# A change to a kernel

A Trainium2 kernel in raw Bass. Each change is traced through the code before it is run; then its result is given, and at the end why.

## The inputs

From the reference program:

~~~python
D_MODEL = 2048
BATCH = 1
SEQ = 256
DEPTH = 1
GLA_HEADS = 4
GLA_DK = (D_MODEL // 2) // GLA_HEADS
GLA_DV = D_MODEL // GLA_HEADS
GLA_GATE_RANK = 16
GLA_GATE_NORMALIZER = 16.0
GLA_CHUNK = 64
MLA_HEADS = 16
MLA_Q_RANK = D_MODEL // 4
MLA_KV_RANK = 512
MLA_NOPE = 128
MLA_ROPE = 64
MLA_V = 128
ROPE_THETA = 10000.0
Q_BLOCK = 128
FFN_HIDDEN = ((8 * D_MODEL // 3 + 255) // 256) * 256
NORM_EPS = 1e-6
N_MOD = 6
IN_WIDTHS = (GLA_HEADS * GLA_DK, GLA_HEADS * GLA_DK, GLA_HEADS * GLA_DV, GLA_HEADS * GLA_DV,
             GLA_GATE_RANK, MLA_Q_RANK, MLA_KV_RANK, MLA_ROPE, D_MODEL, D_MODEL)
IN_TOTAL = sum(IN_WIDTHS)
DEPTH_2 = 2
MEM_LEN = 256
HEAD_DIM = 128
MIX_W = D_MODEL
MEM_HEADS = 4
MEM_W = MEM_HEADS * HEAD_DIM
POOL_W = MIX_W - MEM_W
POOL_WINDOWS = (2, 4, 8, 16)
POOL_GROUPS = len(POOL_WINDOWS)
POOL_GC = POOL_W // POOL_GROUPS
NSA_W = MIX_W - MEM_W
NSA_HEADS = NSA_W // HEAD_DIM
NSA_KV_HEADS = 4
NSA_GROUP = NSA_HEADS // NSA_KV_HEADS
CMP_LEN = 32
def setup_inputs(seed=0):
    out = dict(first_inputs(seed))
    for name, value in second_inputs(seed + 1).items():
        if name != "x":
            out[name + "_2"] = value
    return out
def setup_inputs(seed=0):
    import zlib
    import numpy as np
    out = dict(_drawn_inputs(seed))
    spreads = {}
    factors = {'norm_mix_g': 8.0,
     'gla_onorm_g': 8.0,
     'mla_q_norm_g': 8.0,
     'mla_kv_norm_g': 8.0,
     'norm_ffn_g': 8.0,
     'mem_norm_g_2': 8.0,
     'a_pool_scale_2': 2.737,
     'kv_norm_g_2': 8.0,
     'cmp_pe_2': 4.339}
    for name, (base, spread) in spreads.items():
        noise = np.random.default_rng([zlib.crc32(name.encode()), seed]).standard_normal(out[name].shape)
        drawn = base * np.exp(spread * noise) if base else spread * noise
        out[name] = __import__('jax').numpy.asarray(drawn.astype(out[name].dtype))
    for name, factor in factors.items():
        out[name] = (out[name] * factor).astype(out[name].dtype)
    return out
~~~

## The kernel

This version passes the check below. Parts that the changes do not touch are left out, as marked.

~~~python
import math
from contextlib import ExitStack
import numpy as np
import concourse.bass as bass
from concourse import mybir
F32 = mybir.dt.float32
F32R = mybir.dt.float32r
I32 = mybir.dt.int32
ALU = mybir.AluOpType
ACT = mybir.ActivationFunctionType
AX = mybir.AxisListType
P = 128
S = 256
TT = S // P
D = 2048
DC = D // P
NT = 512
BLK = NT // P
# ... lines 19 to 21 left out
MLA_H, NOPE, ROPE, QR, KVR = 16, 128, 64, 512, 512
HALF_H = MLA_H // 2
FFN = 5632
FFN_PARTS = (6, 5)
MEM_H, HD = 4, 128
POOL_W, POOL_G, POOL_GC = 1536, 4, 384
NSA_H, NSA_G = 12, 4
CMP_LEN, CMP_STRIDE, CMP_HID = 32, 16, 256
NCMP = (S - CMP_LEN) // CMP_STRIDE + 1
# ... lines 31 to 50 left out
GLA_SLOTS = LEVELS + 1
# ... lines 52 to 65 left out
        at, w = CONST[name]
# ... lines 67 to 99 left out
    def __init__(self, name, tiles, kp, kc=4, width=NT, split=True, mode="T", dmas=1, rider=False):
        self.name, self.tiles, self.kp, self.kc, self.width = name, tiles, kp, kc, width
        self.split, self.mode, self.dmas, self.rider = split, mode, dmas, rider
# ... lines 103 to 106 left out
        self.body, self.turns = (b, tiles // b) if tiles % b == 0 and (b * kp) % 4 == 0 and mode != "A" else (tiles, 1)
# ... lines 108 to 135 left out
G = {}
# ... lines 137 to 155 left out
    _g.p1, _g.t1 = _p, _t
# ... lines 157 to 159 left out
    G[_g.name] = _g
# ... lines 161 to 195 left out
class Steps:
    def __init__(self, eng, sem):
        self.eng, self.sem, self.n = eng, sem, 0
    def wait(self, ins):
        self.n += 1
        ins.then_inc(self.sem, 1)
        self.eng.wait_ge(self.sem, self.n)
def program(nc, A, out):
    with ExitStack() as ctx:
# ... lines 205 to 208 left out
        KB = 1024
        RAW, WHI, WLO, XB, HB, OB, BIG, SMALL = (k * KB for k in (0, 32, 48, 64, 80, 112, 144, 192))
        def at(name, off, shape, dt=F32):
            return nc.alloc_sbuf_tensor_at(name, shape, dt, offset=base + off)
# ... lines 213 to 218 left out
        o_hi = at("o_hi", OB, [P, DC, S], F32R)
        o_lo = at("o_lo", OB + 16 * KB, [P, DC, S], F32R)
# ... lines 221 to 243 left out
        gate_b = at("gate_b", BIG, [P, DC, S])
        cq = at("cq", OB, [P, BLK, S])
        ckv = at("ckv", OB + 4 * KB, [P, BLK, S])
        cq_hi = at("cq_hi", BIG + 32 * KB, [P, BLK, S], F32R)
        cq_lo = at("cq_lo", BIG + 36 * KB, [P, BLK, S], F32R)
        ckv_hi = at("ckv_hi", BIG + 40 * KB, [P, BLK, S], F32R)
        ckv_lo = at("ckv_lo", BIG + 44 * KB, [P, BLK, S], F32R)
        mla_q = at("mla_q", HB, [P, HALF_H, S])
# ... lines 252 to 257 stand in the diff
        o_tmp = at("o_tmp", OB, [P, 2, BLK * S])
        h_tmp = at("h_tmp", HB, [P, BLK * S])
        sw_hi = at("sw_hi", BIG, [P, 24, S], F32R)
        sw_lo = at("sw_lo", BIG + 24 * KB, [P, 24, S], F32R)
        u_t = at("u_t", BIG, [P, 12, S])
        pool_hi = at("pool_hi", BIG + 12 * KB, [P, 12, S], F32R)
        pool_lo = at("pool_lo", BIG + 24 * KB, [P, 12, S], F32R)
        silu_z = at("silu_z", BIG + 36 * KB, [P, 12, S])
        run_a = at("run_a", OB, [P, 12, S])
        run_b = at("run_b", OB + 12 * KB, [P, 12, S])
        mem_q = at("mem_q", BIG, [P, MEM_H, S])
        mem_z = at("mem_z", BIG + 4 * KB, [P, MEM_H, S])
        pool_tmp = at("pool_tmp", BIG + 8 * KB, [P, 3 * S])
        mem_k = at("mem_k", HB + 8 * KB, [P, MEM_H, S])
        mem_v = at("mem_v", HB + 12 * KB, [P, TT, NT])
        kc = at("kc", BIG, [P, NSA_G, S])
# ... lines 274 to 278 left out
        nsa_q = at("nsa_q", BIG + 24 * KB, [P, NSA_H, S])
        z_pe = at("z_pe", OB, [P, CMP_LEN, NSA_G * NCMP])
        hidden = at("hidden", OB + 8 * KB, [P, 2, NSA_G * NCMP])
        k_cmp = at("k_cmp", OB + 16 * KB + 13 * KB, [P, NSA_G * NCMP])
        v_cmp = at("v_cmp", OB + 16 * KB + 14 * KB, [NCMP, NSA_G * HD])
        out_rows = at("out_rows", BIG, [P, TT, D])
        small = [SMALL]
        def keep(name, shape, dt=F32):
            off = small[0]
            small[0] += (4 * int(np.prod(shape[1:])) + 31) // 32 * 32
            assert base + small[0] <= nc.sbuf_usable_end, small[0]
            return at(name, off, shape, dt)
        const = keep("const", [P, CONST_W])
        cols = keep("cols", [P, VEC_W])
        mod = keep("mod", [P, 6 * DC])
        gain_eff = keep("gain_eff", [P, 2, DC])
        c_act = keep("c_act", [P, DC])
        rope_cos = keep("rope_cos", [P, S])
# ... lines 297 to 307 stand in the diff
        tile_ps = [ctx.enter_context(nc.psum_tensor(f"tile_ps{i}", [P, 1024], F32)) for i in range(2)]
        misc_ps = [ctx.enter_context(nc.psum_tensor(f"misc_ps{i}", [P, 1024], F32)) for i in range(2)]
        bank = [misc_ps[i // 2][:, (i % 2) * 512:(i % 2 + 1) * 512] for i in range(4)]
        def cst(name):
            a, w = CONST[name]
            return const[:, a:a + w]
        def vec(name, i=0, n=1):
# ... lines 315 to 321 stand in the diff
        SCRATCH, SOURCE, DEST, GAIN = {}, {}, {}, {}
        SHIFT = {"mix": mod[:, 0:DC], "ffn": mod[:, 3 * DC:4 * DC]}
        for name_, scr, src_, dst_, gain_ in (
                ("mem0", b_scr, mem_t[:], H_OUT, vec("mem_norm_g_2", 0, DC)),
                ("mem1", b_scr, mem_t[:], H_OUT, vec("mem_norm_g_2", DC, DC)),
# ... lines 327 to 342 left out
        piece_done = sem("piece_done")
# ... lines 344 to 351 left out
        ld_pos, ld_gla, ld_gk = sem("ld_pos"), sem("ld_gla"), sem("ld_gk")
# ... lines 353 to 358 left out
        tab_arg, tab_ready = sem("tab_arg"), sem("tab_ready")
# ... lines 360 to 363 left out
        at_s, at_masked, at_max, at_exp = sem("at_s"), sem("at_masked"), sem("at_max"), sem("at_exp")
        at_p, at_t, at_pt, at_o, at_fin = (sem(f"at_{n}") for n in ("p", "t", "pt", "o", "fin"))
# ... lines 366 to 381 left out
        def ffn_cols(part):
            first = sum(FFN_PARTS[:part]) * NT
            return lambda i, tb, g, q: ffn_in[:, 4 * q:4 * q + 4,
                                              bass.ds(i * (g.body // 2 * NT) + first + tb // 2 * NT + tb % 2 * FFN, NT)]
        def ffn_rows(part):
            c0 = sum(FFN_PARTS[:part]) * BLK
            def src(i, tb, g, q):
# ... lines 389 to 393 left out
        SRC = {"mem_k0": plain(mem_kv[0], 0), "mem_v0": plain(mem_kv[0], NT),
# ... lines 395 to 413 left out
        for hf in range(2):
# ... lines 415 to 437 left out
        def tile_is_done(eng, g, i, tb):
            eng.wait_ge(piece_done, g.p0 + (tb + 1) * g.kp + per(i, g.body * g.kp))
        def last_taken(eng, g, i, tb):
            t = g.t0 + tb - 1
            eng.wait_ge(taken[t % 2], t // 2 + 1 + per(i, g.body // 2))
        def ring(g, tb, q):
            return g.r0 + tb * g.slots + q * (g.slots // g.kp)
        def ring_ada(g, tb, q):
# ... lines 446 to 487 stand in the diff
        U0, FIN0 = {}, {}
        n_u = n_f = 0
        for name, us in UNITS.items():
            U0[name], FIN0[name] = n_u, n_f
            n_u += len(us)
            n_f += sum(u["last"] for u in us)
            UNITS[name] = us
        block = ctx.enter_context(nc.Block())
        @block.sync
        def _(sp):
            x_in, mem_in = A["x"][0], A["mem_2"][0]
            sp.dma_start(const[:], A["const"]).then_inc(ld_const, 16)
            n_vec = 0
            for name, (at0, w) in VECTORS.items():
                v = A[name]
# ... lines 503 to 530 left out
            def load(name):
                g = G[name]
                for i, _ in turns(sp, g):
                    for tb in range(g.body):
                        for q in range(g.kp):
# ... lines 536 to 540 left out
                            src = SRC[name](i, tb, g, q)
# ... lines 542 to 554 left out
            def mem_kv_load(i, name, after):
                sp.wait_ge(piece_done, G[after].p1)
                if i == 0:
                    sp.wait_ge(st_mkv, 64)
                sp.dma_start(mem_k[:].rearrange("p h n -> p (h n)"), mem_store[i][:, 0]).then_inc(ld_mkv, 16)
                sp.dma_start(mem_v[:].rearrange("p t n -> p (t n)"), mem_store[i][:, 1]).then_inc(ld_mkv, 16)
# ... lines 561 to 567 left out
            sp.dma_start(gla_const[:].rearrange("p a b c -> p (a b c)"), A["gla_const"]).then_inc(ld_gla, 16)
            sp.dma_start(gk_w[:], A["gla_gk_w"][0]).then_inc(ld_gk, 16)
            sp.dma_start(gk_b[:], A["gla_gk_b"]).then_inc(ld_gk, 16)
# ... lines 571 to 580 left out
            for name in ("pool_out", "nsa_kc", "nsa_vc", "nsa_ks", "nsa_vs", "nsa_kw", "nsa_vw",
                         "cmp_k1", "cmp_k2", "cmp_v1", "cmp_v2", "nsa_q", "nsa_gl", "nsa_zq", "nsa_qm", "nsa_zm"):
# ... lines 583 to 585 left out
            for tt in range(TT):
# ... lines 587 to 590 left out
            sp.wait_ge(st_mkv, 64)
        @block.gpsimd
        def _(pool):
            for i, name in enumerate(("positions", "positions_2")):
                if i:
                    all_taken(pool, G["mem_v1"])
# ... lines 597 to 604 stand in the diff
                return nc.tensor.matmul(o, l, r, start=start, stop=stop, skip_group_check=True)
            def product(name, x_hi, x_lo=None, ready=()):
                g = G[name]
                for s_, v_ in ready:
                    pe.wait_ge(s_, v_)
                for i, _ in turns(pe, g):
                    for tb in range(g.body):
# ... lines 612 to 615 left out
                        for q in range(g.kp):
# ... lines 617 to 627 left out
                            for c in range(g.kc):
                                k = q * g.kc + c
                                begin, end = k == 0, k == g.kp * g.kc - 1
                                for a, (wi, xx) in enumerate(passes):
                                    first, final = begin and a == 0, end and a == len(passes) - 1
# ... lines 633 to 649 left out
                            last.then_inc(piece_done, 1)
# ... lines 651 to 661 left out
            def norm(name):
                n = N[name]
                for j in range(n.n // 2):
# ... lines 665 to 667 left out
                    for e in range(2):
                        last = mm(bank[0][:, 0:S], ones, SCRATCH[name][0][:, j % 2, e * S:(e + 1) * S],
                                  j == 0 and e == 0, j == n.n // 2 - 1 and e == 1)
                    last.then_inc(nm_acc, 1)
            def rotate(name, rot, chunks):
                for j, t in enumerate(chunks):
                    k = ROPE0[name] + j
                    if k >= 2:
                        pe.wait_ge(rp_done, k - 1)
                    mm(bank[1 + k % 2][:, 0:t.shape[-1]], rot, t, True, True).then_inc(rp_rot, 1)
            def attention(name):
                us, u0, f0 = UNITS[name], U0[name], FIN0[name]
# ... lines 680 to 710 stand in the diff
            pe.wait_ge(ld_vec, 16 * N_VEC_DMA)
            for t in range(3):
                n = min(P, VEC_W - t * P)
                last = nc.tensor.transpose(bank[0][:, t * P:t * P + n], vec_rows[0:n, t, :], ident[0:n, 0:n])
            last.then_inc(vec_turned, 1)
            for k in range(8):
                if k % 4 == 0:
                    pe.wait_ge(ld_x if k else ld_mem, 16)
                src = x_rows if k >= 4 else mem_rows
                if k >= 2:
                    pe.wait_ge(turn_out[k % 2], k // 2)
                for c in range(4):
                    for tt in range(TT):
                        last = nc.tensor.transpose(tile_ps[k % 2][:, c * S + tt * P:c * S + (tt + 1) * P],
                                                   src[:, tt, (k % 4 * 4 + c) * P:(k % 4 * 4 + c + 1) * P], ident)
# ... lines 726 to 753 left out
            def decays(e):
                hd, tt, d = e // 4, e // 2 % 2, e % 2
# ... lines 756 to 765 left out
            def gla_scores(k):
                hd, tt = k // 2, k % 2
# ... lines 768 to 777 left out
                if tt:
                    if hd:
                        pe.wait_ge(gl_out, hd)
# ... lines 781 to 783 left out
            def gla_output(hd):
                pe.wait_ge(gl_red, 2 * hd + 2)
# ... lines 786 to 886 left out
        def _(act):
            own = Steps(act, act_step)
            f = nc.scalar.activation
            def cut(g, i, s_, p, r):
                act.wait_ge(landed[r % 4], LANDED[r] + per(i, 16 * g.body * g.slots // 4))
                if s_ >= 2:
                    act.wait_ge(piece_done, p - 1 + per(i, g.body * g.kp))
                f(w_hi[s_ % 2][:], w_raw[r % 4][:], ACT.Copy).then_inc(cut_hi, 1)
# ... lines 895 to 909 left out
            def copy_to(dst, func=ACT.Copy, scale=1.0, pre=()):
                def take(i, tb, g, ps, tk):
# ... lines 912 to 916 left out
                    src = ps[0:d.shape[0], 0:n]
                    if len(d.shape) == 3:
                        src = src.rearrange("p (a b) -> p a b", a=d.shape[1])
                    elif len(d.shape) == 4:
                        src = src.rearrange("p (a b c) -> p a b c", a=d.shape[1], b=d.shape[2])
                    f(d, src, func, scale=scale).then_inc(tk, 1)
# ... lines 923 to 927 left out
            def norm(name):
                n = N[name]
                sq = SCRATCH[name][0]
                src = SOURCE[name]
                for j in range(n.n // 2):
                    if j >= 2 or n.k:
                        act.wait_ge(nm_acc, n.a0 + j - 1 if j >= 2 else n.a0)
                    f(sq[:, j % 2, :].rearrange("p (a b) -> p a b", a=2), src(slice(2 * j, 2 * j + 2)),
                      ACT.Square).then_inc(nm_sq, 1)
                act.wait_ge(nm_var, n.k + 1)
                f(rstd[:], var[:], ACT.Sqrt).then_inc(nm_std, 1)
                if n.split:
                    tmp, hi = SCRATCH[name][1], DEST[name][0]
                    shift = SHIFT.get(name)
                    for c in range(n.n):
                        act.wait_ge(nm_t, n.c0 + c + 1)
                        f(hi[:, c, :], tmp[:, c % 2, :], ACT.Identity,
                          bias=shift[:, c:c + 1] if shift is not None else 0.0).then_inc(nm_hi, 1)
            def attention(name):
                us, u0 = UNITS[name], U0[name]
# ... lines 948 to 971 stand in the diff
                    dst = x if k >= 4 else mem_t
                    f(dst[:, k % 4 * 4:k % 4 * 4 + 4, :], tile_ps[0][:].rearrange("p (a b) -> p a b", a=4),
                      ACT.Copy).then_inc(turn_out[0], 1)
            act.wait_ge(vec_ready, 1)
            f(c_act[:], vec("c", 0, DC), ACT.Silu).then_inc(c_ready, 1)
# ... lines 977 to 980 left out
            for li in range(2):
                if li:
                    norm("mem1")
                product(f"mem_k{li}", copy_to(lambda i, tb, g, li=li: mem_k_out[:, li]))
                product(f"mem_v{li}", copy_to(lambda i, tb, g, li=li: mem_v_out[:, li]))
            norm("mix")
            stored = [(st_mkv, 64)]
            pair = lambda c0: (lambda i, tb, g: qk[:, bass.ds(per(i, 2 * g.body) + 2 * tb, 2), c0:c0 + 2, :])
# ... lines 989 to 992 left out
            for tt in range(TT):
                act.wait_ge(z_ready, tt + 1)
                la = log_a[:, tt, :]
                own.wait(f(la, misc_ps[tt][:], ACT.Abs))
                own.wait(f(la, la, ACT.Exp, scale=-1.0))
                f(la, la, ACT.Ln, bias=1.0).then_inc(z_abs, 1)
            for k in range(2 * GLA_H):
                for e in (2 * k, 2 * k + 1):
# ... lines 1001 to 1005 left out
                    f(decay[e % 2][:], misc_ps[e % 2][:].rearrange("p (a b) -> p a b", a=GLA_SLOTS),
                      ACT.Exp).then_inc(gl_ex, 1)
                if k % 2 == 0 and k:
                    hd = k // 2 - 1
                    act.wait_ge(gl_o, hd + 1)
                    f(qk[:, hd], tile_ps[1][:].rearrange("p (a b) -> p a b", a=4), ACT.Copy).then_inc(gl_out, 1)
            act.wait_ge(gl_o, GLA_H)
            f(qk[:, GLA_H - 1], tile_ps[1][:].rearrange("p (a b) -> p a b", a=4), ACT.Copy).then_inc(gl_out, 1)
            act.wait_ge(gl_out, GLA_H)
            for hd in range(GLA_H):
                norm(f"gla{hd}")
# ... lines 1017 to 1023 left out
            product("gla_wo")
            product("mla_cq", copy_to(lambda i, tb, g: cq[:, :, :], pre=[(piece_done, G["gla_wo"].p1)]))
            product("mla_ckv", copy_to(lambda i, tb, g: ckv[:, :, :]))
            product("mla_kr", copy_to(lambda i, tb, g: k_rope[:, :]))
            product("gate_b", copy_to(chunks(gate_b), ACT.Sigmoid, pre=[(taken[b], (G["gla_g"].t1 - b + 1) // 2) for b in range(2)]))
            all_taken(act, G["mla_ckv"])
# ... lines 1030 to 1036 stand in the diff
                product(f"mla_v{hf}", copy_to(lambda i, tb, g: mla_v[:, :, tb * NT:(tb + 1) * NT]))
                attention(f"mla{hf}")
            product("mla_wo")
            product("w_out")
            all_taken(act, G["w_out"])
            norm("ffn")
# ... lines 1043 to 1060 left out
            f(pool_hi[:], run_b[:], ACT.Copy).then_inc(pl_hi, 1)
# ... lines 1062 to 1084 left out
            def gate_take(i, tb, g, ps, tk):
                f(gates[:], ps[:].rearrange("p (a b) -> p a b", a=2)[:, :, 0:3 * NSA_H], ACT.Sigmoid).then_inc(tk, 1)
# ... lines 1087 to 1095 left out
            for k in (0, 2):
                act.wait_ge(turned, 8 + k + 1)
                f(out_rows[:, k // 2, 0:1024], tile_ps[0][:], ACT.Copy).then_inc(turn_out[0], 1)
        @block.vector
        def _(dve):
            v = nc.vector
            own = Steps(dve, dve_step)
# ... lines 1103 to 1124 left out
            def ada_piece(g, i, tb, q):
# ... lines 1126 to 1131 left out
                for c in range(4):
                    k = 4 * q + c
                    if k == 0:
                        ins = v.tensor_scalar(acc, w[:, c, :], c_act[:, 0:1], None, ALU.mult)
                    else:
# ... lines 1137 to 1140 left out
                        ins = v.scalar_tensor_tensor(acc, w[:, c, :], c_act[:, k:k + 1], acc, ALU.mult, ALU.add)
                    if c < 3:
                        ins.then_inc(ada_step, 1)
                    else:
                        ins.then_inc(ada_done, 1)
            def take_mod(a0, a1):
                dve.wait_ge(ada_sum, a1)
                m = slice(BLK * a0, BLK * a1)
                own.wait(v.tensor_tensor(mod[:, m], bank[3][:, m], vec("ada_b", 0, 6 * DC)[:, m], ALU.add))
            def gain(name, k, part):
                own.wait(v.scalar_tensor_tensor(gain_eff[:, k, :], mod[:, part * DC:(part + 1) * DC], 1.0,
                                                vec(name, 0, DC), ALU.add, ALU.mult))
            def step(i, tb, g, j, ins):
                ins.then_inc(tile_step, 1)
                k = STEPS[g.name]
                dve.wait_ge(tile_step, STEP0[g.name] + k * tb + j + 1 + per(i, k * g.body))
            def in_chunks(t, n=BLK):
                return t.rearrange("p (a b) -> p a b", a=n)
            def some(t, i, tb, g, n=BLK):
                return t[:, bass.ds(per(i, g.body * n) + tb * n, n), :]
            def split_to(i, tb, g, j, src, hi, lo, tk):
                step(i, tb, g, j, v.tensor_copy(hi, src))
                v.tensor_tensor(lo, src, f32(hi), ALU.subtract).then_inc(tk, 1)
            def norm(name):
                n = N[name]
                src, gain = SOURCE[name], GAIN[name]
# ... lines 1167 to 1169 left out
                v.tensor_scalar(var[:], bank[0][:, 0:S], 1.0 / (n.n * P), EPS, ALU.mult, ALU.add).then_inc(nm_var, 1)
                dve.wait_ge(nm_std, n.k + 1)
                own.wait(v.reciprocal(rstd[:], rstd[:]))
                if not n.split:
                    for c in range(n.n):
                        v.scalar_tensor_tensor(DEST[name][0][:, c, :], src(c), gain[:, c:c + 1], rstd[:],
                                               ALU.mult, ALU.mult).then_inc(nm_plain, 1)
# ... lines 1177 to 1179 left out
                for c in range(n.n + 1):
                    if c < n.n:
                        if n.c0 + c:
                            dve.wait_ge(nm_lo, n.c0 + max(c - 1, 0))
                        v.scalar_tensor_tensor(tmp[:, c % 2, :], src(c), gain[:, c:c + 1], rstd[:],
                                               ALU.mult, ALU.mult).then_inc(nm_t, 1)
                    if c:
                        e = c - 1
                        dve.wait_ge(nm_hi, n.c0 + e + 1)
                        if shift is None:
                            ins = v.tensor_tensor(lo[:, e, :], tmp[:, e % 2, :], f32(hi[:, e, :]), ALU.subtract)
                        else:
                            ins = v.scalar_tensor_tensor(lo[:, e, :], tmp[:, e % 2, :], shift[:, e:e + 1],
                                                         f32(hi[:, e, :]), ALU.add, ALU.subtract)
                        ins.then_inc(nm_lo, 1)
            def rotate(name, chunks, cos=None, sin=None):
                for j, t in enumerate(chunks):
                    k = ROPE0[name] + j
                    n = t.shape[-1] if len(t.shape) == 2 else t.shape[1] * t.shape[2]
                    dve.wait_ge(rp_rot, k + 1)
                    if k:
                        dve.wait_ge(rp_done, k)
                    src = bank[1 + k % 2][:, 0:n]
                    tmp = var[:, 0:n]
                    if len(t.shape) == 3:
                        src, tmp = (a.rearrange("p (a b) -> p a b", a=t.shape[1]) for a in (src, tmp))
                    v.tensor_tensor(tmp, src, sin if sin is not None else rope_sin[:], ALU.mult)
# ... lines 1207 to 1259 stand in the diff
                own.wait(v.tensor_scalar(t, a, 1.0 / (2 * math.pi), big, ALU.mult, ALU.add))
                own.wait(v.tensor_scalar(t, t, -big, None, ALU.add))
                hi = 6.28125
                mid = float(np.float32(round((2 * math.pi - hi) * 2 ** 20) / 2 ** 20))
                for c in (hi, mid, 2 * math.pi - hi - mid):
                    own.wait(v.scalar_tensor_tensor(a, t, -c, a, ALU.mult, ALU.add))
                pi = 3.1415925
                own.wait(v.tensor_scalar(a, a, pi, -pi, ALU.min, ALU.max))
                v.scalar_tensor_tensor(t, a, -1.0, a, ALU.mult, ALU.max).then_inc(tab_arg, 1)
                dve.wait_ge(tab_ready, 2 * k + 2)
            v.memset(half_pi, math.pi / 2).then_inc(dve_step, 1)
            own.n += 1
            dve.wait_ge(dve_step, 1)
            dve.wait_ge(vec_turned, 1)
            v.tensor_copy(cols[:], bank[0][:, 0:VEC_W]).then_inc(vec_ready, 1)
            for k in range(8):
                if k % 2:
                    dve.wait_ge(turned, k + 1)
                    dst = x if k >= 4 else mem_t
                    v.tensor_copy(dst[:, k % 4 * 4:k % 4 * 4 + 4, :], in_chunks(tile_ps[1][:])).then_inc(turn_out[1], 1)
# ... lines 1280 to 1291 left out
            for li in range(2):
                if li:
                    dve.wait_ge(piece_done, G["mem_v0"].p1)
# ... lines 1295 to 1309 left out
            for k in range(2 * GLA_H):
                hd, tt = k // 2, k % 2
                if k:
                    dve.wait_ge(gl_att, k)
                for d in range(2):
# ... lines 1315 to 1321 left out
                    v.tensor_tensor(k_lev[:, d, 0:LEVELS, :], kk.broadcast_to([P, LEVELS, P]), ex[:, 0:LEVELS, :],
                                    ALU.mult).then_inc(gl_qk, 1)
                dve.wait_ge(gl_att, k + 1)
                if tt == 0 and hd:
                    dve.wait_ge(gl_o, hd)
                sc = tile_ps[0][:].rearrange("p (l i) -> p l i", l=GLA_SLOTS)
                own.wait(v.tensor_tensor(sc, sc, gla_const[:, 2], ALU.mult))
                if tt:
                    v.tensor_copy(gla_att[:, 1, :], tile_ps[1][:, 0:P])
                v.tensor_reduce(gla_att[:, 2 * tt, :], tile_ps[0][:].rearrange("p (l i) -> p i l", l=GLA_SLOTS),
                                AX.X, ALU.add).then_inc(gl_red, 1)
# ... lines 1333 to 1375 left out
            def residual(tmp, part=None):
                def take(i, tb, g, ps, tk):
# ... lines 1378 to 1382 left out
                    gate = mod[:, bass.ds(per(i, g.body * BLK) + part * DC + tb * BLK, BLK)].unsqueeze(2)
# ... lines 1384 to 1391 left out
            def up(i, tb, g, ps, tk):
# ... lines 1393 to 1404 left out
                at_ = bass.ds(per(i, n * BLK) + tb // 2 * BLK, BLK)
                hi, lo = sw_hi[:, at_, :], sw_lo[:, at_, :]
# ... lines 1407 to 1418 left out
            src, bufs = u_t, (run_a, run_b)
            for j in range(POOL_G):
# ... lines 1421 to 1423 left out
                src = d
            for g_ in range(POOL_G):
# ... lines 1426 to 1430 left out
                ins = v.scalar_tensor_tensor(run_b[:, cs, :], s_[:, cs, :], 0.5 ** (g_ + 1), u_t[:, cs, :],
# ... lines 1432 to 1441 left out
            def pool_take(i, tb, g, ps, tk):
# ... lines 1443 to 1446 left out
                scale = cols[:, a:a + 3].unsqueeze(2).broadcast_to([P, 3, S])
# ... lines 1448 to 1461 left out
            for n_, (kv, t) in enumerate((("k", kc), ("v", vc))):
                if n_:
                    dve.wait_ge(piece_done, G["cmp_k1"].p1)
                for a in range(2):
                    z = t[:].rearrange("p g (n b) -> p b g n", b=CMP_STRIDE)[:, :, :, a:a + NCMP]
                    for gg in range(NSA_G):
                        pe_ = vec("cmp_pe_2", n_ * CMP_LEN + 16 * a, 16).unsqueeze(2).broadcast_to([P, 16, NCMP])
                        ins = v.tensor_tensor(z_pe[:, 16 * a:16 * a + 16, gg * NCMP:(gg + 1) * NCMP], z[:, :, gg, :],
# ... lines 1470 to 1511 left out
    A = {name[3:]: nc.dram_tensor(name, a.shape, mybir.dt.from_np(a.dtype), kind="ExternalInput").ap()
         for name, a in arrays.items()}
# ... lines 1514 to 1517 left out
~~~

## The check

Each version is built for the chip and then run in the instruction-level simulator with its race detector on. The run must end, and the outputs must be finite and agree with the reference within bounds. A version can fail by a data race, a semaphore race, a deadlock, NaN or inf, wrong values, a read of memory that it has not written, or a refusal by the build. The simulator fills memory that was never written with NaN and refuses most reads of bytes that still belong to an earlier tile.

## Change 1, to the kernel above

~~~diff
--- before.py
+++ after.py
@@ -252,6 +252,7 @@
         mla_k = at("mla_k", HB + 8 * KB, [P, HALF_H, S])
         mla_qr = at("mla_qr", HB + 16 * KB, [P, BLK, S])
         mla_v = at("mla_v", HB + 20 * KB, [P, TT, HALF_H * P])
+        probs = at("probs", HB + 28 * KB, [P, 2, 2 * S])
         mla_tmp = at("mla_tmp", BIG + 32 * KB, [P, BLK * S])
         nscratch_o = at("nscratch_o", OB + 8 * KB, [P, 2, 2 * S])
         ntmp_o = at("ntmp_o", OB + 12 * KB, [P, 2, S])
@@ -297,11 +298,10 @@
         rope_sin = keep("rope_sin", [P, S])
         rstd = keep("rstd", [P, S])
         var = keep("var", [P, S])
-        probs = keep("probs", [P, 3, S])
-        probs_t = keep("probs_t", [P, 2, TT, P])
-        stats = keep("stats", [P, 16])
-        ada_acc = [probs[:, 0:2, :].rearrange("p a b -> p (a b)"),
-                   probs_t[:].rearrange("p a b c -> p (a b c)")]
+        probs_t = keep("probs_t", [P, 2, 2 * TT * P])
+        angles = at("angles", small[0] - 4 * KB, [P, 3, S])
+        stats = keep("stats", [P, 20])
+        ada_acc = [probs_t[:, i, :] for i in range(2)]
         gates = keep("gates", [P, TT, 3 * NSA_H])
         k_rope = keep("k_rope", [P, S])
         assert small[0] <= (nc.sbuf_usable_end - base), small
@@ -315,7 +315,7 @@
             a, _ = VECTORS[name]
             return cols[:, a + i:a + i + n]
         ident, ones = cst("ident"), cst("ones")
-        half_pi = stats[:, 15:16]
+        half_pi = stats[:, 16:17]
         h_hi32, h_lo32 = h_hi[:].bitcast(F32), h_lo[:].bitcast(F32)
         b_scr, o_scr = (nscratch_b, ntmp_b), (nscratch_o, ntmp_o)
         H_OUT = (h_hi, h_lo)
@@ -446,42 +446,48 @@
             return ring(g, tb, q) + (g.mode != "A")
         def psum_tile(g, tb):
             return tile_ps[(g.t0 + tb) % 2], taken[(g.t0 + tb) % 2]
+        def pair_unit(h, tt, nk, scores, v, apart=1, **rest):
+            unit = dict(nk=nk, scale=HD ** -0.5, add=None, mul=None, gate=None, z=None, first=True, last=True,
+                        q=slice(tt * P, tt * P + P), apart=apart,
+                        scores=[scores(h + e * apart) for e in range(2)], v=[v(h + e * apart) for e in range(2)])
+            unit.update(rest)
+            return unit
         def mla_units(hf):
-            units = []
-            for h in range(HALF_H):
-                r = slice(64 * (h % 2), 64 * (h % 2) + 64)
-                for tt in range(TT):
-                    q = slice(tt * P, tt * P + P)
-                    nk = (tt + 1) * P
-                    units.append(dict(
-                        scores=[(mla_q[:, h, q], mla_k[:, h, 0:nk]), (mla_qr[r, h // 2, q], k_rope[r, 0:nk])],
-                        nk=nk, scale=(NOPE + ROPE) ** -0.5, add=cst("causal")[:, 2 * P - nk:2 * P], gate=None,
-                        mul=None, v=[mla_v[:, j, h * P:(h + 1) * P] for j in range(tt + 1)], first=True, last=True,
-                        chunk=hf * HALF_H + h, q=q, z=None))
-            return units
+            def unit(h, tt):
+                q, nk = slice(tt * P, tt * P + P), (tt + 1) * P
+                def scores(h):
+                    r = slice(64 * (h % 2), 64 * (h % 2) + 64)
+                    return [(mla_q[:, h, q], mla_k[:, h, 0:nk]), (mla_qr[r, h // 2, q], k_rope[r, 0:nk])]
+                return pair_unit(h, tt, nk, scores, lambda h: [mla_v[:, j, h * P:(h + 1) * P] for j in range(tt + 1)],
+                                 scale=(NOPE + ROPE) ** -0.5, add=cst("causal")[:, 2 * P - nk:2 * P],
+                                 apart=2, chunk=hf * HALF_H + h)
+            return [unit(h, tt) for h in range(HALF_H) if h % 4 < 2 for tt in range(TT)]
         def mem_units():
-            return [dict(scores=[(mem_q[:, h, tt * P:tt * P + P], mem_k[:, h, :])], nk=S, scale=HD ** -0.5, add=None,
-                         gate=None, mul=None, v=[mem_v[:, j, h * P:(h + 1) * P] for j in range(TT)], first=True,
-                         last=True, chunk=12 + h, q=slice(tt * P, tt * P + P), z=mem_z[:, h, tt * P:tt * P + P])
-                    for h in range(MEM_H) for tt in range(TT)]
+            def unit(h, tt):
+                q = slice(tt * P, tt * P + P)
+                return pair_unit(h, tt, S, lambda h: [(mem_q[:, h, q], mem_k[:, h, :])],
+                                 lambda h: [mem_v[:, j, h * P:(h + 1) * P] for j in range(TT)],
+                                 chunk=12 + h, z=mem_z[:, h:h + 2, q])
+            return [unit(h, tt) for h in range(0, MEM_H, 2) for tt in range(TT)]
         def nsa_units():
             units = []
-            for h in range(NSA_H):
-                g = h // (NSA_H // NSA_G)
-                gv = slice(g * HD, (g + 1) * HD)
+            group = lambda h: h // (NSA_H // NSA_G)
+            gv = lambda h: slice(group(h) * HD, (group(h) + 1) * HD)
+            for h in range(0, NSA_H, 2):
                 for tt in range(TT):
-                    q = slice(tt * P, tt * P + P)
-                    nk = (tt + 1) * P
-                    common = dict(scale=HD ** -0.5, chunk=h, q=q, z=silu_z[:, h, q])
-                    units.append(dict(common, scores=[(nsa_q[:, h, q], k_cmp[:, g * NCMP:(g + 1) * NCMP])], nk=NCMP,
-                                      add=cst("cmp_add")[:, tt * NCMP:(tt + 1) * NCMP],
-                                      mul=cst("cmp_mul")[:, tt * NCMP:(tt + 1) * NCMP],
-                                      gate=gates[:, tt, 3 * h:3 * h + 1], v=[v_cmp[:, gv]], first=True, last=False))
+                    q, nk = slice(tt * P, tt * P + P), (tt + 1) * P
+                    gate = lambda b: gates[:, tt, 3 * h + b:3 * h + b + 4:3]
+                    rest = dict(chunk=h, z=silu_z[:, h:h + 2, q])
+                    at_ = slice(tt * NCMP, (tt + 1) * NCMP)
+                    units.append(pair_unit(
+                        h, tt, NCMP, lambda h: [(nsa_q[:, h, q], k_cmp[:, group(h) * NCMP:(group(h) + 1) * NCMP])],
+                        lambda h: [v_cmp[:, gv(h)]], add=cst("cmp_add")[:, at_], mul=cst("cmp_mul")[:, at_],
+                        gate=gate(0), last=False, **rest))
                     for b, (k, v) in enumerate(((ks, vs), (kw, vw))):
-                        units.append(dict(common, scores=[(nsa_q[:, h, q], k[:, g, 0:nk])], nk=nk,
-                                          add=cst("causal")[:, 2 * P - nk:2 * P], mul=None,
-                                          gate=gates[:, tt, 3 * h + 1 + b:3 * h + 2 + b],
-                                          v=[v[:, j, gv] for j in range(tt + 1)], first=False, last=b == 1))
+                        units.append(pair_unit(
+                            h, tt, nk, lambda h: [(nsa_q[:, h, q], k[:, group(h), 0:nk])],
+                            lambda h: [v[:, j, gv(h)] for j in range(tt + 1)],
+                            add=cst("causal")[:, 2 * P - nk:2 * P], gate=gate(1 + b), first=False, last=b == 1, **rest))
             return units
         UNITS = {"mla0": mla_units(0), "mla1": mla_units(1), "mem_a": mem_units(), "nsa": nsa_units(),
                  "mem_b": mem_units()}
@@ -597,8 +603,8 @@
                     for j in range(2):
                         pool.dma_start(mem_store[j][:, 0], mem_k_out[:, j].rearrange("p h n -> p (h n)")).then_inc(st_mkv, 16)
                         pool.dma_start(mem_store[j][:, 1], mem_v_out[:, j].rearrange("p t n -> p (t n)")).then_inc(st_mkv, 16)
-                    pool.wait_ge(at_t, U0["mem_a"] + len(UNITS["mem_a"]))
-                pool.dma_start(probs[:, 2, :].bitcast(I32), A[name].broadcast_to([P, S])).then_inc(ld_pos, 16)
+                    pool.wait_ge(at_o, U0["mem_a"] + len(UNITS["mem_a"]))
+                pool.dma_start(angles[:, 2, :].bitcast(I32), A[name].broadcast_to([P, S])).then_inc(ld_pos, 16)
         @block.tensor
         def _(pe):
             def mm(o, l, r, start, stop):
@@ -680,31 +686,39 @@
                 n, fins = len(us), f0
                 for s_ in range(n + 3):
                     if s_ < n:
-                        u = us[s_]
+                        u, nk = us[s_], us[s_]["nk"]
                         if u0 + s_ >= 2:
                             pe.wait_ge(at_masked, u0 + s_ - 1)
-                        for e, (l, r) in enumerate(u["scores"]):
-                            last = mm(bank[s_ % 2][:, 0:u["nk"]], l, r, e == 0, e == len(u["scores"]) - 1)
+                        for hd, pairs in enumerate(u["scores"]):
+                            for e, (l, r) in enumerate(pairs):
+                                last = mm(bank[s_ % 2][:, hd * nk:(hd + 1) * nk], l, r, hd == 0 and e == 0,
+                                          e == len(pairs) - 1)
                         last.then_inc(at_s, 1)
                     if 0 <= s_ - 2 < n:
                         e, u = s_ - 2, us[s_ - 2]
                         pe.wait_ge(at_p, u0 + e + 1)
                         if u0 + e:
                             pe.wait_ge(at_pt, u0 + e)
-                        for j in range(len(u["v"])):
-                            k = min(P, u["nk"] - j * P)
-                            last = nc.tensor.transpose(bank[2][0:k, j * P:(j + 1) * P],
-                                                       probs[:, (u0 + e) % 3, j * P:j * P + k], ident)
+                        nk, nv = u["nk"], len(u["v"][0])
+                        for hd in range(2):
+                            for j in range(nv):
+                                k = min(P, nk - j * P)
+                                a = hd * nv + j
+                                last = nc.tensor.transpose(bank[2][0:k, a * P:(a + 1) * P],
+                                                           probs[:, (u0 + e) % 2, hd * nk + j * P:hd * nk + j * P + k], ident)
                         last.then_inc(at_t, 1)
                     if 0 <= s_ - 3 < n:
                         e, u = s_ - 3, us[s_ - 3]
                         pe.wait_ge(at_pt, u0 + e + 1)
                         if u["first"] and fins:
                             pe.wait_ge(at_fin, fins)
-                        for j, v in enumerate(u["v"]):
-                            k = min(P, u["nk"] - j * P)
-                            last = mm(bank[3][:, 0:P], v, probs_t[0:k, (u0 + e) % 2, j, :],
-                                      u["first"] and j == 0, u["last"] and j == len(u["v"]) - 1)
+                        nv = len(u["v"][0])
+                        for hd, vs_ in enumerate(u["v"]):
+                            for j, v in enumerate(vs_):
+                                k = min(P, u["nk"] - j * P)
+                                a = hd * nv + j
+                                last = mm(bank[3][:, hd * P:(hd + 1) * P], v, probs_t[0:k, (u0 + e) % 2, a * P:(a + 1) * P],
+                                          u["first"] and a == 0, u["last"] and j == nv - 1)
                         fins += u["last"]
                         last.then_inc(at_o, 1)
             pe.wait_ge(ld_const, 16)
@@ -948,24 +962,25 @@
                 n = len(us)
                 for s_ in range(n + 2):
                     if s_ < n:
-                        k = u0 + s_
-                        p = probs[:, k % 3, 0:us[s_]["nk"]]
+                        k, nk = u0 + s_, us[s_]["nk"]
                         act.wait_ge(at_max, k + 1)
-                        f(p, p, ACT.Exp, bias=stats[:, k % 4:k % 4 + 1],
-                          accum_out=stats[:, 4 + k % 4:5 + k % 4]).then_inc(at_exp, 1)
+                        for hd in range(2):
+                            p = probs[:, k % 2, hd * nk:(hd + 1) * nk]
+                            c = 2 * (k % 2) + hd
+                            last = f(p, p, ACT.Exp, bias=stats[:, c:c + 1], accum_out=stats[:, 4 + c:5 + c])
+                        last.then_inc(at_exp, 1)
                     if 0 <= s_ - 2 < n:
                         k, u = u0 + s_ - 2, us[s_ - 2]
                         act.wait_ge(at_t, k + 1)
                         if k >= 2:
                             act.wait_ge(at_o, k - 1)
-                        nv = len(u["v"])
+                        w = 2 * len(u["v"][0]) * P
                         r = min(P, u["nk"])
-                        f(probs_t[0:r, k % 2, 0:nv, :], bank[2][0:r, 0:nv * P].rearrange("p (a b) -> p a b", a=nv),
-                          ACT.Copy).then_inc(at_pt, 1)
+                        f(probs_t[0:r, k % 2, 0:w], bank[2][0:r, 0:w], ACT.Copy).then_inc(at_pt, 1)
             def tables(k):
                 act.wait_ge(tab_arg, k + 1)
-                f(rope_sin[:], probs[:, 1, :], ACT.Sin).then_inc(tab_ready, 1)
-                f(rope_cos[:], probs[:, 0, :], ACT.Sin, scale=-1.0, bias=half_pi).then_inc(tab_ready, 1)
+                f(rope_sin[:], angles[:, 1, :], ACT.Sin).then_inc(tab_ready, 1)
+                f(rope_cos[:], angles[:, 0, :], ACT.Sin, scale=-1.0, bias=half_pi).then_inc(tab_ready, 1)
             for k in range(8):
                 if k % 2 == 0:
                     act.wait_ge(turned, k + 1)
@@ -1030,7 +1045,7 @@
             norm("cq")
             norm("ckv")
             for hf in range(2):
-                free = [(piece_done, G["gate_b"].p1)] if hf == 0 else [(at_o, U0["mla0"] + 2 * HALF_H)]
+                free = [(piece_done, G["gate_b"].p1)] if hf == 0 else [(at_o, U0["mla0"] + len(UNITS["mla0"]))]
                 product(f"mla_qn{hf}", copy_to(lambda i, tb, g: mla_q[:, 4 * tb:4 * tb + 4, :], pre=free))
                 product(f"mla_qr{hf}", copy_to(lambda i, tb, g: mla_qr[:, :, :]))
                 product(f"mla_k{hf}", copy_to(lambda i, tb, g: mla_k[:, 4 * tb:4 * tb + 4, :]))
@@ -1207,53 +1222,61 @@
                     own.wait(v.tensor_tensor(t, t, cos if cos is not None else rope_cos[:], ALU.mult))
                     v.tensor_tensor(t, t, tmp, ALU.add).then_inc(rp_done, 1)
                 dve.wait_ge(rp_done, k + 1)
+            def both(t):
+                return t.unsqueeze(1).broadcast_to([P, 2, t.shape[-1]])
             def attention(name):
                 us, u0, fins = UNITS[name], U0[name], FIN0[name]
                 n = len(us)
                 for s_ in range(n + 4):
-                    if s_ < n:
-                        u, k = us[s_], u0 + s_
-                        p = probs[:, k % 3, 0:u["nk"]]
-                        dve.wait_ge(at_s, k + 1)
-                        if k >= 3:
-                            dve.wait_ge(at_t, k - 2)
-                        if u["add"] is None:
-                            v.tensor_scalar(p, bank[s_ % 2][:, 0:u["nk"]], u["scale"], None, ALU.mult).then_inc(at_masked, 1)
-                        else:
-                            v.scalar_tensor_tensor(p, bank[s_ % 2][:, 0:u["nk"]], u["scale"], u["add"],
-                                                   ALU.mult, ALU.add).then_inc(at_masked, 1)
-                        dve.wait_ge(at_masked, k + 1)
-                        v.tensor_reduce(stats[:, k % 4:k % 4 + 1], p, AX.X, ALU.max, negate=True).then_inc(at_max, 1)
-                    if 0 <= s_ - 1 < n:
-                        u, k = us[s_ - 1], u0 + s_ - 1
-                        p = probs[:, k % 3, 0:u["nk"]]
-                        r = stats[:, 8 + k % 2:9 + k % 2]
-                        dve.wait_ge(at_exp, k + 1)
-                        own.wait(v.reciprocal(r, stats[:, 4 + k % 4:5 + k % 4]))
-                        if u["mul"] is not None:
-                            rg = stats[:, 10 + k % 2:11 + k % 2]
-                            own.wait(v.tensor_tensor(rg, r, u["gate"], ALU.mult))
-                            v.scalar_tensor_tensor(p, p, rg, u["mul"], ALU.mult, ALU.mult).then_inc(at_p, 1)
-                        elif u["gate"] is not None:
-                            v.tensor_scalar(p, p, r, u["gate"], ALU.mult, ALU.mult).then_inc(at_p, 1)
-                        else:
-                            v.tensor_scalar(p, p, r, None, ALU.mult).then_inc(at_p, 1)
                     if 0 <= s_ - 4 < n and us[s_ - 4]["last"]:
                         u, k = us[s_ - 4], u0 + s_ - 4
                         dve.wait_ge(at_o, k + 1)
-                        hi, lo = o_hi[:, u["chunk"], u["q"]], o_lo[:, u["chunk"], u["q"]]
-                        src = bank[3][:, 0:P]
+                        pair = slice(u["chunk"], u["chunk"] + u["apart"] + 1, u["apart"])
+                        hi, lo = o_hi[:, pair, u["q"]], o_lo[:, pair, u["q"]]
+                        src = in_chunks(bank[3][:, 0:2 * P], 2)
                         if fins:
                             dve.wait_ge(at_fin, fins)
                         fins += 1
                         if u["z"] is not None:
-                            own.wait(v.tensor_tensor(var[:, 0:P], src, u["z"], ALU.mult))
-                            src = var[:, 0:P]
+                            own.wait(v.tensor_tensor(in_chunks(var[:], 2), src, u["z"], ALU.mult))
+                            src = in_chunks(var[:], 2)
                         own.wait(v.tensor_copy(hi, src))
                         v.tensor_tensor(lo, src, f32(hi), ALU.subtract).then_inc(at_fin, 1)
+                    if s_ < n:
+                        u, k = us[s_], u0 + s_
+                        w = 2 * u["nk"]
+                        p, sc = in_chunks(probs[:, k % 2, 0:w], 2), in_chunks(bank[s_ % 2][:, 0:w], 2)
+                        dve.wait_ge(at_s, k + 1)
+                        if k >= 2:
+                            dve.wait_ge(at_t, k - 1)
+                        if u["add"] is None:
+                            ins = v.tensor_scalar(p, sc, u["scale"], None, ALU.mult)
+                        else:
+                            ins = v.scalar_tensor_tensor(p, sc, u["scale"], both(u["add"]), ALU.mult, ALU.add)
+                        ins.then_inc(at_masked, 1)
+                        dve.wait_ge(at_masked, k + 1)
+                        c = 2 * (k % 2)
+                        v.tensor_reduce(stats[:, c:c + 2], p, AX.X, ALU.max, negate=True).then_inc(at_max, 1)
+                    if 0 <= s_ - 1 < n:
+                        u, k = us[s_ - 1], u0 + s_ - 1
+                        c = 2 * (k % 2)
+                        p = in_chunks(probs[:, k % 2, 0:2 * u["nk"]], 2)
+                        r = stats[:, 8 + c:10 + c]
+                        dve.wait_ge(at_exp, k + 1)
+                        own.wait(v.reciprocal(r, stats[:, 4 + c:6 + c]))
+                        if u["gate"] is not None:
+                            rg = stats[:, 12 + c:14 + c]
+                            own.wait(v.tensor_tensor(rg, r, u["gate"], ALU.mult))
+                            r = rg
+                        rr = r.unsqueeze(2).broadcast_to([P, 2, u["nk"]])
+                        ins = v.tensor_tensor(p, p, rr, ALU.mult)
+                        if u["mul"] is not None:
+                            own.wait(ins)
+                            ins = v.tensor_tensor(p, p, both(u["mul"]), ALU.mult)
+                        ins.then_inc(at_p, 1)
             def tables(k):
                 dve.wait_ge(ld_pos, 16 * (k + 1))
-                pos, a, t = probs[:, 2, :], probs[:, 1, :], probs[:, 0, :]
+                pos, a, t = angles[:, 2, :], angles[:, 1, :], angles[:, 0, :]
                 own.wait(v.tensor_copy(a, pos.bitcast(I32)))
                 own.wait(v.tensor_scalar(a, a, cst(("freq_mla", "freq_nsa")[k]), None, ALU.mult))
                 big = 1.5 * 2.0 ** 23
~~~

### Trace

1. Hunks in order.
- `probs` moves to HB+28 KB, [P,2,512], 4 KiB, ending at HB+32 KB = OB.
- `probs_t` becomes [P,2,512]; `angles` aliases its first 3 KiB; `stats` has 20 columns; `ada_acc` is the two `probs_t` slots.
- `half_pi` moves to column 16.
- Units hold two heads: mla 8 per half (heads h, h+2), mem 4, nsa 36.
- The pool DMA writes `angles[:, 2]` after `at_o`.
- PE: two heads share `bank[s_ % 2]`, `bank[2]`, `bank[3]`; `probs` ring 3 to 2.
- ACT: two Exp per unit, wider copy, `tables` on `angles`, `free` count.
- DVE: finish block first, paired operands, `at_t` wait k-1.

2. Do the PSUM groups survive sharing a bank? The Trainium skill, "PSUM — Partial Sum Buffer", states that a first matmul clears the bits of the whole bank and that later groups on disjoint columns overwrite. Scores start only at `hd == 0 and e == 0`; head 1 writes columns nk..2nk, at most 512, with bits clear. In `bank[3]`, `u["first"] and a == 0` clears once; head 1 overwrites columns 128..255, and nsa branches 2 and 3 add onto set bits. The transposes fill `bank[2]` up to a=3, 512 columns. Accumulation is right.

3. Row tiles. The same page warns that two row tiles may not write one bank at once. With `apart=2`, h in {0,1,4,5} pairs with {2,3,6,7}; both share `h % 2`, so a bank sees one slice `r`. Order per bank: full, half, full, half on the same rows. Consecutive units alternate banks. `pair = slice(chunk, chunk+3, 2)` gives chunks h and h+2, matching `scores(h + e * apart)`.

4. Indices. `gate(b)` at h=10, b=2 is `32:36:3`, columns 32 and 35 of 36; at h=0, b=0 columns 0 and 3. The lambdas in `pair_unit` are called at once, so `k`, `v`, `q` are current. `stats`: max 0-3, sums 4-7, `r` 8-11, `rg` 12-15, `half_pi` 16; no overlap. For NCMP=15, heads sit at columns 0:15 and 15:30, the transposes write `bank[2][0:15, 0:256]`, the copy and matmul read 15 rows. `var` [P,256] holds 2×128.

5. Deadlock? PE order per step: S(s), T(s-2), O(s-3). DVE: F(s-4), M(s), N(s-1). ACT: E(s), C(s-2). With u0=0: step 0 S0, M0, E0; step 1 S1, M1, E1, N0. Step 2: S2 needs `at_masked` 1, T0 needs `at_p` 1 (N0), M2 needs `at_t` 1 (T0), C0 needs `at_t` 1. Step 3: T1 needs `at_pt` 1 (C0); O0 follows. Step 4: F0 needs `at_o` 1; PE's O1 needs `at_fin` 1 from F0, DVE's first act of that step. Last, n=8: O7 at PE step 10 needs F6 at DVE step 10, which needs O6 of step 9. No cycle forms.

6. `probs` slot reuse. M(k) overwrites the slot of k-2 after `at_t >= k - 1`, the last transpose of k-2, which waited `at_p`, itself behind `at_exp`. That chain also covers `stats`: the max columns are rewritten after E(k-2), the sums by E(k) after `at_max`, later than N(k-2). The two Exp touch disjoint columns, and the increment on the last follows the form of one in-order engine. `rg` and `r` are rewritten only after M(k) has seen T(k-2). F's write of `var` is behind `dve.wait_ge(at_fin, fins)`. `bank[2]` is guarded by `at_pt`, `bank[3]` by `at_fin`.

7. Semaphore counts. `U0` and `FIN0` come from `len(us)`: mla0 0, mla1 8, mem_a 16, nsa 20, mem_b 56. `free` waits `at_o` 8, the last mla0 output. Each attention semaphore has one incrementing engine, once per unit or per last unit.

8. Is `probs` at HB+28 KB clear of live data? `mla_v` ends at 20+8 = 28 KB, `mem_k` spans 8-12, `mem_v` 12-16. The range is also the last 4 KiB of the HB region, where h_hi and h_lo presumably lie; their declarations and those of ks, vs, kw, vw are left out. For mla, the first M waits `at_s`, a PE increment after `mla_q` was written behind `(piece_done, G["gate_b"].p1)`, the wait that already frees HB. For mem_a and nsa, S0 is issued on PE after the products of that layer, and matmuls complete in order, so M0 follows those reads of h. Whether h is read after mem_a or nsa, and how later h writes are ordered after the last transpose, lies in lines left out. That `mem_k` and `mem_v` load into HB shows h dead there before mem_a.

9. `angles` against `ada_acc`. Before, `tables` used `probs[:, 0:3]` and `ada_acc[0]` was `probs[:, 0:2]`; the DMA's slot 2 was shared with no accumulator. Now `angles[:, 0:2]` is `ada_acc[0]`, and `angles[:, 2]` is the first 1 KiB of `ada_acc[1]`. The first pool DMA has no wait. Does DVE write `ada_acc[1]` before it lands? `tables(0)` waits `ld_pos` 16, reads `pos` under `own.wait`, and ends on `tab_ready` 2. The old overlap of `ada_acc[0]` with `a` and `t` forced `tables(0)` either before the first `ada_piece` or after the PE sums. If before, the DMA has landed and both accumulators are free. If after, the unguarded DMA would race. The call site is left out (lines 1280 to 1291, the start of the DVE program, is where it fits).

10. Second table. The DMA waits `at_o` 20: O19 is the last reader of `probs_t`, behind C19. DVE's writes of `a` and `t` wait `ld_pos` 32, so they inherit that order. The next writer of `probs_t` is C20, behind T20, N20 and M20 on DVE; the nsa rotation needs the tables, so `tables(1)` with `tab_ready` 4 precedes. In mla, C0 overwrites `ada_acc`; the old `probs_t` was `ada_acc[1]` and `probs` was `ada_acc[0]`, overwritten by M0, which is earlier than C0. If `ada_piece` ran after `tables(1)` it would matter, but `mod` is needed in layer one. `angles` is written under its own name before each read.

11. Legality. `both(...)` is a zero-step middle dimension on an SBUF input; `scalar_tensor_tensor` gets three-dimensional operands with one PSUM input. `tensor_reduce` with AX.X maps [P,2,nk] to [P,2]. `hi` is a stepped F32R output of 128-element runs. All SBUF inputs of these DVE instructions start at partition 0. `angles` starts 4 KiB below `small[0]`, aligned. SMALL shrinks: 3 KiB + 2 KiB become 4 KiB, `stats` grows 64 to 96 bytes.

12. Weighing. No fault follows from the printed lines. The riskiest new accesses are the first DMA into `angles[:, 2]` over `ada_acc[1]`, closed by `dve.wait_ge(ld_pos, 16 * (k + 1))` when `tables(0)` precedes the accumulators, and `probs` inside HB, closed for mla by the `gate_b` wait and `at_s`. A race in either is possible only through unseen lines; a refusal of a broadcast operand ranks below. The forecast is a pass.

Verdict before the run: it passes the check (chance of passing: 66 in 100).

### Result

The version passed the check.

## Why change 1 passed

A near version failed with a data race:

~~~text
PsumBankConflict: PSUM bank conflict (core 0): PE WRITE(misc_ps0) and the earlier PE WRITE(misc_ps0) both use PSUM bank 4, partitions 0-31, and nothing orders them: the earlier instruction is PE instruction #5986 and engine PE is only synchronized with PE instructions through #5984. PSUM collision: two Tensor Engine matmuls from different row tiles (stationary operands at SBUF partitions 0 and 64, tiling mode 64x128) write the same PSUM bank quadrant (partitions 0-127 and 0-127) without ordering. The PE array runs different row tiles of one tiling mode concurrently; on trn2 this is NRT error 1004 (PSUM_COLLISION) at 4 or more fp32 columns per matmul and silently wrong sums at 1-2 columns.
[cut]
~~~

From that version to this one:

~~~diff
--- before.py
+++ after.py
@@ -447,8 +447,8 @@
         def psum_tile(g, tb):
             return tile_ps[(g.t0 + tb) % 2], taken[(g.t0 + tb) % 2]
-        def pair_unit(h, tt, nk, scores, v, **rest):
+        def pair_unit(h, tt, nk, scores, v, apart=1, **rest):
             unit = dict(nk=nk, scale=HD ** -0.5, add=None, mul=None, gate=None, z=None, first=True, last=True,
-                        q=slice(tt * P, tt * P + P), scores=[scores(h + e) for e in range(2)],
-                        v=[v(h + e) for e in range(2)])
+                        q=slice(tt * P, tt * P + P), apart=apart,
+                        scores=[scores(h + e * apart) for e in range(2)], v=[v(h + e * apart) for e in range(2)])
             unit.update(rest)
             return unit
@@ -461,6 +461,6 @@
                 return pair_unit(h, tt, nk, scores, lambda h: [mla_v[:, j, h * P:(h + 1) * P] for j in range(tt + 1)],
                                  scale=(NOPE + ROPE) ** -0.5, add=cst("causal")[:, 2 * P - nk:2 * P],
-                                 chunk=hf * HALF_H + h)
-            return [unit(h, tt) for h in range(0, HALF_H, 2) for tt in range(TT)]
+                                 apart=2, chunk=hf * HALF_H + h)
+            return [unit(h, tt) for h in range(HALF_H) if h % 4 < 2 for tt in range(TT)]
         def mem_units():
             def unit(h, tt):
@@ -1232,5 +1232,5 @@
                         u, k = us[s_ - 4], u0 + s_ - 4
                         dve.wait_ge(at_o, k + 1)
-                        pair = slice(u["chunk"], u["chunk"] + 2)
+                        pair = slice(u["chunk"], u["chunk"] + u["apart"] + 1, u["apart"])
                         hi, lo = o_hi[:, pair, u["q"]], o_lo[:, pair, u["q"]]
                         src = in_chunks(bank[3][:, 0:2 * P], 2)
~~~

The change puts the score matmuls of two heads into one PSUM bank, `bank[s_ % 2][:, hd * nk:(hd + 1) * nk]`. In mla each head adds a 64-row matmul, `(mla_qr[r, h // 2, q], k_rope[r, 0:nk])`, where `r` starts at partition 0 for an even head and 64 for an odd one.

The Trainium skill, "PSUM — Partial Sum Buffer", states that different row tiles may not write one bank at the same time and that software must order them. The message states the same rule.

The near version paired `h` and `h + 1` through `range(0, HALF_H, 2)`, so one unit held both slices. PE issues head 0 full, head 0 half, head 1 full, head 1 half, with no wait between. The message names stationary operands at partitions 0 and 64 writing `misc_ps0`, which holds `bank[0]` and `bank[1]`; these are the two half matmuls of one mla unit, since the mla pairing is all that differs between the two versions. The original kernel held one head per unit, so a bank saw one slice at a time.

Here `apart=2` with `h % 4 < 2` pairs 0-2, 1-3, 4-6 and 5-7, so both heads share `r`. A bank changes slice only two units later, behind `pe.wait_ge(at_masked, u0 + s_ - 1)`, which follows `at_s`. The stepped `pair` slice sends the outputs to chunks h and h+2. The check shown ran in the simulator.

On a chip. No chip run of this version is shown, and a pass in the simulator leaves that open.

The trace in hindsight. Step 3 decided it: `apart=2` keeps one row slice per bank within a unit. It omitted the change of slice in one bank between units 0 and 2, which the `at_masked` wait closes.

Step 6 holds. Step 7 is false for `FIN0`: it sums `u["last"]`, not `len(us)`, and nsa has 12 last units, so `FIN0` of mem_b is 32. The counts 8, 16, 20, 56 are right for `U0`, and the offsets recount correctly.

Steps 8, 9 and 10 rested on left-out lines: the later use of h under `probs`, and the call sites of `tables`. The pass settles these doubts, and the broadcast operands of step 11, for the build and the simulator.

To carry over. When a change packs the matmuls of two heads into one PSUM bank, check the start partition of each stationary operand with fewer than 128 rows. Two matmuls of one tiling mode from different row tiles need separate banks or bank quadrants, or a wait or an explicit drain between them.
